# A change to a kernel

A Trainium2 kernel in Tile. Each change is traced through the code before it is run; then its result is given, and at the end why.

## The inputs

From the reference program:

~~~python
D_MODEL = 2048
BATCH = 1
SEQ = 256
DEPTH = 1
CHUNK = 64
PLE_DIM = 256
EPS = 1e-6
ATT_HEAD_DIM = 64
ATT_WIDTH = D_MODEL // 2
ATT_HEADS = ATT_WIDTH // ATT_HEAD_DIM
BAND_CHUNKS = 9
MAX_REL_DIST = 256
GLA_HEADS = 4
GLA_WIDTH = D_MODEL // 2
GLA_DV = GLA_WIDTH // GLA_HEADS
GLA_KEY_WIDTH = GLA_WIDTH // 2
GLA_DK = GLA_KEY_WIDTH // GLA_HEADS
GLA_GATE_RANK = 16
GLA_GATE_TAU = 16.0
MIX_WIDTH = ATT_WIDTH + GLA_WIDTH
IN_SPLITS = (ATT_WIDTH, ATT_WIDTH, ATT_WIDTH,
             GLA_KEY_WIDTH, GLA_KEY_WIDTH,
             GLA_WIDTH, GLA_WIDTH,
             GLA_GATE_RANK)
IN_PROJ_WIDTH = sum(IN_SPLITS)
D_FF = 5632
CONV_WIDTH = 3
HEAD_DIM = 64
A_Q_HEADS = 16
A_KV_HEADS = 4
A_GROUP = A_Q_HEADS // A_KV_HEADS
WINDOW = 128
B_HEADS = 16
BLOCK = 128
D_FF_2 = ((8 * D_MODEL // 3 + 255) // 256) * 256
A_Q_W = A_Q_HEADS * HEAD_DIM
A_KV_W = A_KV_HEADS * HEAD_DIM
B_W = B_HEADS * HEAD_DIM
IN_WIDTH = sum(IN_SPLITS_2)
_drawn_inputs = setup_inputs
def setup_inputs(seed=0):
    out = dict(first_inputs(seed))
    for name, value in second_inputs(seed + 1).items():
        if name != "x":
            out[name + "_2"] = value
    return out
def setup_inputs(seed=0):
    import zlib
    import numpy as np
    out = dict(_drawn_inputs(seed))
    spreads = {}
    factors = {'b_ffn_conv': 3.537,
     'norm_ple_w': 6.219,
     'norm_mix_g_2': 5.25,
     'sink_logits_2': 34.841,
     'norm_ffn_g_2': 4.071,
     'norm_final_g_2': 7.633}
    for name, (base, spread) in spreads.items():
        noise = np.random.default_rng([zlib.crc32(name.encode()), seed]).standard_normal(out[name].shape)
        drawn = base * np.exp(spread * noise) if base else spread * noise
        out[name] = __import__('jax').numpy.asarray(drawn.astype(out[name].dtype))
    for name, factor in factors.items():
        out[name] = (out[name] * factor).astype(out[name].dtype)
    return out
~~~

## The kernel

This version passes the check below. Parts that the changes do not touch are left out, as marked.

~~~python
import math
from collections import deque
from contextlib import ExitStack
import numpy as np
import concourse.bass as bass
from concourse import mybir
F32 = mybir.dt.float32
F32R = mybir.dt.float32r
I32 = mybir.dt.int32
AF = mybir.ActivationFunctionType
ALU = mybir.AluOpType
X = mybir.AxisListType.X
PSUM = bass.MemoryType.PSUM
P = 128
T = 256
D = 2048
KD = D // P
EPS = 1e-6
D_FF = 5632
KF = D_FF // P
HEADS = 16
HD = 64
GH = 4
DK = 128
DV = 256
CHUNK = 64
A_GROUP = 4
RANK = 16
TAU = 16.0
NEG = -3.0e38
AGAIN = "again"
LOG_SET = "natural_log_exp_and_others"
VEC = {}
# ... lines 34 to 42 left out
NVEC = _at
RAW = 7
HL = 4
AHEAD = 3
LIN = 4
class Src:
    def __init__(self, n):
        self.tile = [None] * n
        self.ready = [False] * n
class Chunk:
    def __init__(self, loads, view, n, needs, mm, before=None, after=None):
        self.loads, self.view, self.n, self.needs = loads, view, n, needs
        self.mm, self.before, self.after = mm, before, after
        self.raw = None
        self.pre_load = self.pre_split = None
        self.hi = self.lo = None
class Builder:
    def __init__(self, tc, ctx, a):
        self.tc, self.nc, self.ctx, self.a = tc, tc.nc, ctx, a
        self.chunks = []
        self.hot = []
        self.live_lin = 0
        self.chain_q = deque()
        self.slots = [None, None]
        self.gla_busy = True
        self.extra = []
        self.act_set = None
    def act(self, out, in_, func, **kw):
        if func in (AF.Exp, AF.Ln):
            if self.act_set != LOG_SET:
                self.nc.scalar.preload_act_table_set(LOG_SET)
                self.act_set = LOG_SET
        elif func not in (AF.Copy, AF.Identity, AF.Square, AF.Abs):
            self.act_set = func
        self.nc.scalar.activation(out, in_, func, **kw)
    def tt(self, out, a, b, op, eng=None):
        (eng or self.nc.vector).tensor_tensor(out, a, b, op)
    def stt(self, out, in0, scalar, in1, op0, op1, eng=None):
        (eng or self.nc.vector).scalar_tensor_tensor(
            out, in0=in0, scalar=scalar, in1=in1, op0=op0, op1=op1
        )
    def vec(self, name, k):
        at, n = VEC[name]
        return self.vecs[:, at + k:at + k + 1]
# ... lines 87 to 106 left out
    def until(self, cond, what):
        n = 0
        while not cond():
            self.step()
            n += 1
            assert n < 500, what
    def idle(self):
        return not (self.hot or self.extra or self.chain_q or any(self.slots))
    def load_ahead(self, upto):
        while self.loaded < min(len(self.chunks), upto):
            ch = self.chunks[self.loaded]
            if ch.pre_load:
                ch.pre_load()
            if ch.loads:
                ch.raw = self.raw_p.tile([P, 1024], F32, tag="raw", name="raw")
            for dst, src in ch.loads:
                self.nc.sync.dma_start(dst(ch.raw), src)
            self.loaded += 1
    def split(self, ch):
        if ch.pre_split:
            ch.pre_split()
        n = ch.n
        ch.hi = self.hl_p.tile([P, 1024], F32R, tag="hi", name="hi")
        ch.lo = self.hl_p.tile([P, 1024], F32R, tag="lo", name="lo")
        raw, shape = ch.view(ch.raw)
        for r, hi, lo in zip(raw, shape(ch.hi[:, :n]), shape(ch.lo[:, :n])):
            self.nc.scalar.copy(hi, r)
            self.nc.vector.tensor_tensor(lo, r, hi.bitcast(F32), ALU.subtract)
    def run(self):
        self.loaded = 0
        done = 0
# ... lines 138 to 151 left out
    def lin_tile(self):
        self.until(lambda: self.live_lin < LIN, bass.MemoryType.PSUM)
        self.live_lin += 1
        return self.lin_p.tile([P, 512], F32, tag="lin", name="lin")
    def job_t(self, w, k0, kn, cols, src, evac, before=None, resident=None, banks=None):
        ps = []
        for b in range(0, kn, 4):
            n = min(4, kn - b)
            r0 = (k0 + b) * P
            loads, view = [], None
            if isinstance(cols, tuple):
                runs = [(0, cols[0], P), (P, cols[1], P)]
                def view(raw, n=n):
                    r = raw[:, :n * 256].rearrange("p (k s m c) -> p k m s c", k=n, s=2, m=2)
                    return [r[:, :, m] for m in range(2)], lambda t: [
                        t.rearrange("p (k m s c) -> p k m s c", k=n, s=2, m=2)[:, :, m]
                        for m in range(2)]
            else:
                runs = [(0, cols, 256)]
                def view(raw, n=n):
                    if resident:
                        return [resident()[:, :, cols:cols + 256]], lambda t: [
                            t.rearrange("p (k m) -> p k m", k=n)]
                    return [raw[:, :n * 256]], lambda t: [t]
            for at, c, wd in () if resident else runs:
                loads.append((
                    lambda t, n=n, at=at, wd=wd: t[:, :n * 256].rearrange(
                        "p (k m) -> p k m", k=n)[:, :, at:at + wd],
                    w[r0:r0 + n * P, c:c + wd].rearrange("(k p) m -> p k m", p=P),
                ))
            def mm(ch, b=b, n=n):
                if b == 0 and banks:
                    ps.extend(banks())
                elif b == 0:
                    ps.extend([self.lin_tile(), self.lin_tile()])
                for m in range(2):
                    for lo in range(2):
                        wt = ch.lo if lo else ch.hi
                        for kk in range(n):
                            k = b + kk
                            at = kk * 256 + m * P
                            self.nc.tensor.matmul(
                                ps[m][:, T:] if lo else ps[m], lhsT=wt[:, at:at + P],
                                rhs=src.tile[k][:, :T] if lo else src.tile[k],
                                start=not lo and k == 0, stop=bool(lo) and k == kn - 1,
                                skip_group_check=True)
            after = None
            if b + n == kn:
                def after():
                    for m in range(2):
                        self.hot.append(evac(m, ps[m]))
            self.chunks.append(Chunk(
                loads, view, n * 256, [(src, b + kk) for kk in range(n)], mm,
                before=None if b else before, after=after))
    def overlap(self, at, n):
        c = self.chunks
        x, y = c[at:at + n], c[at + n:at + 2 * n]
        c[at:at + 2 * n] = x[:-1] + y[:-1] + x[-1:] + y[-1:]
    def job_v(self, w, c0, wd, src, evac):
        cn = 1024 // wd
        ps = []
        for kb in range(0, KD, cn):
            loads = [(
                lambda raw: raw.rearrange("p (k m) -> p k m", k=cn),
                w[kb * P:(kb + cn) * P, c0:c0 + wd].rearrange("(k p) m -> p k m", p=P),
            )]
            def mm(ch, kb=kb):
                if kb == 0:
                    ps.extend([self.lin_tile(), self.lin_tile()])
                for lo in range(2):
                    for t in range(2):
                        for kk in range(cn):
                            k = kb + kk
                            x = src.tile[k]
                            xh = x[:, t * P:(t + 1) * P]
                            xl = x[:, T + t * P:T + (t + 1) * P]
                            wt = (ch.lo if lo else ch.hi)[:, kk * wd:(kk + 1) * wd]
                            if not lo:
                                self.nc.tensor.matmul(
                                    ps[t][:, :wd], lhsT=xl, rhs=wt, start=k == 0, stop=False)
                            self.nc.tensor.matmul(
                                ps[t][:, :wd], lhsT=xh, rhs=wt, start=False,
                                stop=bool(lo) and k == KD - 1)
            after = None
            if kb + cn == KD:
                def after():
                    self.hot.append(evac(0, ps[0]))
                    self.hot.append(evac(1, ps[1]))
            self.chunks.append(Chunk(
                loads, lambda raw: ([raw], lambda t: [t]), 1024,
                [(src, kb + kk) for kk in range(cn)], mm, after=after))
    def free_lin(self):
        self.live_lin -= 1
    def joined(self, ps, n=P, out=None, free=True):
        b = self.tmp.tile([P, T], F32, tag="jb", name="jb")
        self.nc.scalar.copy(b[:n], ps[:n, T:])
        if out is None:
            out = self.tmp.tile([P, T], F32, tag="jo", name="jo")
        self.tt(out[:n], ps[:n, :T], b[:n], ALU.add)
        if free:
            self.free_lin()
        return out
    def scaled_in(self, src, k, pool, tag, x, w):
        t = pool.tile([P, 2 * T], F32R, tag=f"{tag}{k}", name=f"{tag}{k}", bufs=1)
        self.act(t[:, :T], x, AF.Copy, scale=w)
        self.stt(t[:, T:], x, w, t[:, :T].bitcast(F32), ALU.mult, ALU.subtract)
        src.tile[k] = t
        src.ready[k] = True
    def split_in(self, src, k, pool, tag, x):
        t = pool.tile([P, 2 * T], F32R, tag=tag, name=tag, bufs=1)
        self.nc.scalar.copy(t[:, :T], x)
        self.tt(t[:, T:], x, t[:, :T].bitcast(F32), ALU.subtract)
        src.tile[k] = t
        src.ready[k] = True
    def sum_squares(self, acc, x, first):
        g = self.nc.gpsimd
        if first:
            g.tensor_tensor(acc, x, x, ALU.mult)
        else:
            sq = self.tmp.tile([P, T], F32, tag="sq", name="sq")
            g.tensor_tensor(sq, x, x, ALU.mult)
            g.tensor_tensor(acc, acc, sq, ALU.add)
    def rstd(self, out, mean_of, n, dim, eng=None, ready=True):
        eng = eng or self.nc.vector
        m = self.tmp.tile([P, 258], F32, tag="rm", name="rm", bufs=1)[:, :n]
        t = self.tmp.tile([P, 258], F32, tag="rt", name="rt", bufs=1)[:, :n]
        y = self.tmp.tile([P, 258], F32, tag="ry", name="ry", bufs=1)[:, :n]
        mean_of(m)
        self.act(t, m, AF.Ln)
        self.act(y, t, AF.Exp, scale=-0.5)
        yield
        eng.tensor_tensor(t, y, y, ALU.mult)
        eng.tensor_tensor(t, t, m, ALU.mult)
        eng.tensor_scalar(t, t, scalar1=-0.5, scalar2=1.5, op0=ALU.mult, op1=ALU.add)
        eng.tensor_tensor(out, y, t, ALU.mult)
    def bank2(self, slot):
        return self.att_p.tile([P, 2, 512], F32, tag=f"c{slot}", name=f"c{slot}")
    def norm_sums(self, acc, ps, cols=False):
        n = 258 if cols else T
        self.nc.tensor.matmul(ps[:, :T], lhsT=self.ones, rhs=acc, start=True, stop=True)
        if cols:
            for t in range(2):
                self.nc.tensor.matmul(
                    ps[:, T + t:T + t + 1], lhsT=acc[:, t * P:(t + 1) * P], rhs=self.ones[:, 0:1],
                    start=True, stop=True, skip_group_check=True)
        return ps[:, :n]
    def mean_eps(self, ps, dim):
        def f(m):
            self.nc.vector.tensor_scalar(
                m, ps, scalar1=1.0 / dim, scalar2=EPS, op0=ALU.mult, op1=ALU.add)
        return f
    def norm(self, acc, cols=False, wait=0):
        for _ in range(wait):
            yield
        n = 258 if cols else T
        self.inv = None
        inv = self.const.tile([P, 258], F32, tag="inv", name="inv", bufs=2)
        ps = self.norm_sums(acc, self.bank2(1)[:, 0], cols)
        yield
        yield from self.rstd(inv[:, :n], self.mean_eps(ps, D), n, D)
        self.inv = inv
    def new_acc(self):
        return self.const.tile([P, T], F32, tag="acc", name="acc", bufs=1)
    def build(self):
        tc, nc, ctx, a = self.tc, self.nc, self.ctx, self.a
        pool = lambda n, **kw: ctx.enter_context(tc.tile_pool(name=n, **kw))
        self.const = pool("const", bufs=1)
        self.xa = pool("xa", bufs=1)
        self.gp = pool("gp", bufs=1)
        self.raw_p = pool("raw", bufs=RAW)
        self.hl_p = pool("hl", bufs=HL)
        self.tmp = pool("tmp", bufs=2)
        self.lin_p = pool("lin", bufs=LIN, space=PSUM)
        self.att_p = pool("att", bufs=1, space=PSUM)
        c = lambda name, shape, dt=F32: self.const.tile(shape, dt, tag=name, name=name)
        self.vecs = c("vecs", [P, NVEC])
        self.ones = c("ones", [P, P])
        self.ident = c("ident", [P, P])
        self.cum = c("cum", [P, P])
        self.suf = c("suf", [P, P])
        self.sink = c("sink", [P, HEADS])
        self.dist = c("dist", [P, 3 * P])
        self.block1()
        self.ffn("w_ffn_up", "w_ffn_down", conv=True)
        self.ple()
        self.block2()
        self.ffn("w_ffn_in_2", "w_ffn_down_2", conv=False)
        self.run()
        self.until(self.idle, "end")
        self.tail()
    def make_consts(self):
# ... lines 343 to 355 left out
        for i in range(3):
            b = slice(i * P, (i + 1) * P)
            di = self.tmp.tile([P, P], I32, tag="sq", name="di")
            g.iota(di, pattern=[[-1, P]], base=P * (i % 2), channel_multiplier=1)
            g.tensor_copy(d[:, b], di)
            if i % 2:
                g.affine_select(d[:, b], d[:, b], pattern=[[1, P]], compare_op=ALU.is_ge,
                                fill=-NEG, base=-1, channel_multiplier=-1)
            else:
                g.affine_select(d[:, b], d[:, b], pattern=[[-1, P]], compare_op=ALU.is_ge,
                                fill=-NEG, base=0, channel_multiplier=1)
    def block1(self):
# ... lines 368 to 372 left out
        es = ExitStack()
        self.s1 = es.enter_context(self.tc.tile_pool(name="s1", bufs=1))
        s1 = self.s1
        acc = self.new_acc()
        qg, kg, rg = [None] * GH, [None] * GH, [None] * 8
        vt = {}
        st = dict(lr=None, vg=0, va=[0, 0], qk=set(), gla=0, heads=0, zs=False)
        self.st = st
        xq = {}
        def load_x(i):
            def f():
                if i == 0:
                    nc.sync.dma_start(self.vecs, a["vecs"])
                xq[i] = s1.tile([P, 4, T], F32, tag="v4", name="x_in", bufs=4)
                nc.sync.dma_start(xq[i], a["xT"][:, 4 * i:4 * i + 4, :])
            return f
        def scale_x(i):
            def f():
                for k in range(4 * i, 4 * i + 4):
                    xk = xq[i][:, k % 4, :]
                    self.scaled_in(h, k, self.xa, "xa", xk, self.vec("norm_mix_w", k))
                nc.gpsimd.tensor_tensor(xq[i], xq[i], xq[i], ALU.mult)
                if i == 1:
                    nc.gpsimd.tensor_tensor(xq[0], xq[0], xq[1], ALU.add)
                if i == 3:
                    self.hot.append(first_norm())
            return f
        def first_norm():
            yield
            for i in range(2, 4):
                yield
                self.tt(xq[0], xq[0], xq[i], ALU.add)
            yield
            self.tt(xq[0][:, 0:2], xq[0][:, 0:2], xq[0][:, 2:4], ALU.add)
            self.tt(acc, xq[0][:, 0], xq[0][:, 1], ALU.add)
            yield
            yield from self.norm(acc, cols=True)
        def start():
            self.inv = None
            nc.scalar.preload_act_table_set(LOG_SET)
            self.act_set = LOG_SET
            self.make_consts()
            nc.gpsimd.dma_start(self.sink, a["sinks"])
            self.wup = s1.tile([RANK + 1, GH * DK], F32, tag="S", name="wup")
            nc.gpsimd.dma_start(self.wup[0:RANK, :], a["w_gla_gate_up"])
            nc.gpsimd.dma_start(self.wup[RANK:RANK + 1, :], a["b_gla_gate"])
            self.lr = s1.tile([RANK + 1, T], F32, tag="kt", name="lr")
            nc.gpsimd.memset(self.lr, 1.0)
        def evac_plain(dst, tag, bufs=1, done=None):
            def ev(m, ps, i0=0):
                while self.inv is None:
                    yield
                t = self.joined(ps)
                o = s1.tile([P, T], F32, tag=tag(m), name="qk", bufs=bufs)
                nc.gpsimd.tensor_tensor(o, t, self.inv[:, :T], ALU.mult)
                dst(m, o)
            return ev
        def put(lst, i0):
            def f(m, o):
                lst[i0 + m] = o
            return f
        for j in range(2):
            self.job_t(w_in, 0, KD, 3584 + 2 * j * P, h,
                       evac_plain(put(kg, 2 * j), lambda m, j=j: f"kg{2 * j + m}"),
                       before=start if j == 0 else None)
        for i in range(4):
            self.chunks[i].pre_load = load_x(i)
            self.chunks[i].pre_split = scale_x(i)
        for j in range(2):
            self.job_t(w_in, 0, KD, 3072 + 2 * j * P, h,
                       evac_plain(put(qg, 2 * j), lambda m, j=j: f"qg{2 * j + m}"))
        def ev_gate(m, ps):
            while self.inv is None:
                yield
            t = self.joined(ps, RANK)
            nc.gpsimd.tensor_tensor(self.lr[:RANK], t[:RANK], self.inv[:RANK, :T], ALU.mult)
            st["lr"] = True
        def gate_mm(ch):
            ps = self.lin_tile()
            for lo in range(2):
                wt = ch.lo if lo else ch.hi
                for k in range(KD):
                    nc.tensor.matmul(
                        ps[:RANK, T:] if lo else ps[:RANK, :],
                        lhsT=wt[:, k * RANK:(k + 1) * RANK],
                        rhs=h.tile[k][:, :T] if lo else h.tile[k], start=not lo and k == 0,
                        stop=bool(lo) and k == KD - 1, skip_group_check=True)
            self.hot.append(ev_gate(0, ps))
# ... lines 461 to 464 left out
        def ev_v(key, cnt):
            def ev(t, ps):
                while self.inv is None:
                    yield
                if key not in vt:
                    vt[key] = s1.tile([P, 2, 512], F32, tag="v4", name=key, bufs=4)
                self.act(vt[key][:, t, :], ps, AF.Copy, scale=self.inv[:, T + t:T + t + 1])
                self.free_lin()
                cnt()
            return ev
        def bump(k, i=None):
            def f():
                if i is None:
                    st[k] += 1
                else:
                    st[k][i] += 1
            return f
        for v in range(2):
            self.job_v(w_in, 4096 + 512 * v, 512, h, ev_v(f"vg{v}", bump("vg")))
        self.extra.append(self.gla(qg, kg, vt, st))
        for v in range(2):
            self.job_v(w_in, 2048 + 512 * v, 512, h, ev_v(f"va{v}", bump("va", v)))
        qa, ka = {}, {}
        def put2(d, i0):
            def f(m, o):
                d[i0 + m] = o
            return f
        for j in range(4):
            self.job_t(w_in, 0, KD, 2 * j * P, h,
                       evac_plain(put2(qa, 2 * j), lambda m: "qa", 4))
            self.job_t(w_in, 0, KD, 1024 + 2 * j * P, h,
                       evac_plain(put2(ka, 2 * j), lambda m: "ka", 4))
        for t in range(HEADS // 2):
            self.chain_q.append((
                lambda t=t: t in ka and t in qa and st["va"][t // 4] == 2,
                lambda i, t=t: self.band_heads(i, t, qa, ka, vt, y, st)))
        def ev_r(i0):
            def ev(m, ps):
                i = i0 + m
                t = self.joined(ps)
                tag = (f"qg{i}" if i < GH else f"kg{i - GH}")
                while st["gla"] <= (i % GH):
                    yield
                r = s1.tile([P, T], F32, tag=tag, name="r")
                nc.gpsimd.tensor_tensor(r, t, self.inv[:, :T], ALU.mult)
                while st["heads"] < HEADS or st["gla"] < GH:
                    yield
                og = vt[f"vg{i // 4}"][:, i % 2, (i // 2 % 2) * 256:(i // 2 % 2) * 256 + 256]
                self.act(r, r, AF.Silu)
                self.tt(r, r, og, ALU.mult, nc.gpsimd if i % 2 else None)
                yield
                self.put_y(y, 8 + i, r)
# ... lines 517 to 523 left out
        def open_x():
            self.until(lambda: not (self.hot or self.extra or any(self.slots)), "block 1")
            es.close()
            self.xp = self.ctx.enter_context(self.tc.tile_pool(name="xp", bufs=1))
            self.ft = self.ctx.enter_context(self.tc.tile_pool(name="ft", bufs=2))
            for k in range(KD):
                self.xr[k] = self.xp.tile([P, T], F32, tag=f"x{k}", name=f"x{k}")
                nc.gpsimd.dma_start(self.xr[k], a["xT"][:, k, :])
            acc2.append(self.new_acc())
        at = len(self.chunks)
# ... lines 534 to 538 left out
    def put_y(self, y, k, x):
        self.split_in(y, k, self.gp, f"g{k}", x)
    def add_res(self, k, ps):
        x = self.xr[k]
        t = self.tmp.tile([P, T], F32, tag="jo", name="jo")
        self.tt(t, ps[:, :T], x, ALU.add)
        self.tt(x, ps[:, T:], t, ALU.add)
        self.free_lin()
    def ev_res(self, k0, src, wname, pool, tag, acc):
        def ev(m, ps):
            k = k0 + m
            self.add_res(k, ps)
            yield AGAIN
            x = self.xr[k]
            self.scaled_in(src, k, pool, tag, x, self.vec(wname, k))
            self.sum_squares(acc(), x, k == 0)
            if k == KD - 1:
                self.inv = None
                self.hot.append(self.norm(acc(), wait=2))
            yield
        return ev
    def band_heads(self, slot, t, q, k, vt, y, st):
        nc, s1 = self.nc, self.s1
        bias = self.bias
        if t + 1 < HEADS // 2:
            self.load_bias(t + 1)
        ps = self.bank2(slot)
        for r in range(2):
            self.scores(ps[:, r], q[t], k[t], slice(r * HD, r * HD + HD))
        yield
        s = s1.tile([P, 2, 3 * P], F32, tag=f"s{slot}", name="s")
        self.stt(s, ps[:, :, :3 * P], HD ** -0.5, bias, ALU.mult, ALU.add)
        yield from self.softmax(s, s1, slot, None)
        yield
        pt = yield from self.transposed(s, s1, slot)
        yield
        v = vt[f"va{t // 4}"]
        hc = (2 * t % 8) * HD
        po = self.weighted(slot, [v[:, :, hc + r * HD:hc + r * HD + HD] for r in range(2)], pt)
        yield
        self.put_y(y, t, po)
        st["heads"] += 2
    def load_bias(self, t):
        self.bias = self.s1.tile([P, 2, 3 * P], F32, tag="bias", name="bias", bufs=2)
        self.nc.sync.dma_start(
            self.bias, self.a["band_bias"][2 * t:2 * t + 2].rearrange("h p c -> p h c"))
    def scores(self, ps, qt, kt, rows):
        self.nc.tensor.matmul(ps[:, 0:P], lhsT=qt[rows, 0:P], rhs=kt[rows, 0:P], start=True,
                              stop=True)
        self.nc.tensor.matmul(ps[:, P:3 * P], lhsT=qt[rows, P:T], rhs=kt[rows, :], start=True,
                              stop=True, skip_group_check=True)
    def softmax(self, s, pool, slot, sink):
        nc = self.nc
        neg = pool.tile([P, 2, 2], F32, tag=f"neg{slot}", name="neg")
        tot = pool.tile([P, 2, 2], F32, tag=f"tot{slot}", name="tot")
        part = (slice(0, P), slice(P, 3 * P))
        for q in range(2):
            nc.vector.reduce_max(neg[:, q], s[:, :, part[q]], axis=X, negate=sink is None)
        if sink is not None:
            sk = sink.unsqueeze(1).to_broadcast([P, 2, 2])
            es = pool.tile([P, 2, 2], F32, tag=f"es{slot}", name="es")
            self.tt(neg, neg, sk, ALU.max)
            nc.vector.tensor_scalar(neg, neg, scalar1=-1.0, scalar2=None, op0=ALU.mult)
            self.tt(es, neg, sk, ALU.add)
        yield AGAIN
        for q in range(2):
            for r in range(2):
                self.act(s[:, r, part[q]], s[:, r, part[q]], AF.Exp, bias=neg[:, q, r:r + 1],
                         accum_out=tot[:, q, r:r + 1])
        if sink is not None:
            self.act(es, es, AF.Exp)
        yield
        if sink is not None:
            self.tt(tot, tot, es, ALU.add)
        nc.vector.reciprocal(tot, tot)
        for q in range(2):
            n = part[q].stop - part[q].start
            self.tt(s[:, :, part[q]], s[:, :, part[q]],
                    tot[:, q].unsqueeze(2).to_broadcast([P, 2, n]), ALU.mult)
    def transposed(self, s, pool, slot):
        ps = self.bank2(slot)
        for r in range(2):
            for i in range(3):
                self.nc.tensor.transpose(ps[:, r, i * P:(i + 1) * P], s[:, r, i * P:(i + 1) * P],
                                         self.ident)
        yield
        pt = pool.tile([P, 2, 3 * P], F32, tag=f"pt{slot}", name="pt")
        self.nc.scalar.copy(pt, ps[:, :, :3 * P])
        return pt
    def weighted(self, slot, v, pt):
        po = self.bank2(slot)[:, 0]
        for t in range(2):
            for r in range(2):
                o = slice(r * HD, r * HD + HD)
                self.nc.tensor.matmul(
                    po[o, t * P:T], lhsT=v[r][:, t], rhs=pt[:, r, t * T:T + t * P],
                    start=t == 0, stop=t == 1, skip_group_check=True)
        return po[:, :T]
    def gla(self, qg, kg, vt, st):
        nc, s1 = self.nc, self.s1
# ... lines 639 to 644 left out
        for t in range(2):
# ... lines 646 to 649 left out
            e = s1.tile([P, 512], F32, tag="gsq", name="e")
# ... lines 651 to 653 left out
            l = s1.tile([P, 512], F32, tag=f"la{t}", name="la")
# ... lines 655 to 658 left out
        for h in range(GH):
# ... lines 660 to 666 left out
            bl = s1.tile([P, 8], F32, tag="bl", name="bl")
            eb = s1.tile([P, T], F32, tag="eb", name="eb")
            enb = s1.tile([P, T], F32, tag="enb", name="enb")
            ke = s1.tile([P, T], F32, tag="ke", name="ke")
# ... lines 671 to 694 left out
            kt = s1.tile([P, 2, P], F32, tag="kt", name="kt")
            at = s1.tile([P, 2, P], F32, tag="at", name="at")
# ... lines 697 to 711 left out
            sa = s1.tile([P, 3, DV], F32, tag="S", name="S")
# ... lines 713 to 732 left out
            sq = s1.tile([P, 512], F32, tag="gsq", name="sq")
# ... lines 734 to 743 left out
            rs = s1.tile([P, T], F32, tag="enb", name="rs")
# ... lines 745 to 749 left out
    def ffn(self, wu, wd, conv):
# ... lines 751 to 757 left out
        st = {}
        def conv_of(ps, j):
# ... lines 760 to 762 left out
            u = self.ft.tile([P, T], F32, tag="cu", name="cu")
# ... lines 764 to 767 left out
            o = self.ft.tile([P, T], F32, tag="co", name="co", bufs=4)
# ... lines 769 to 773 left out
        for si, (f0, fn) in enumerate(segs):
            g = Src(fn)
            def ev_gate(j0):
                def ev(m, ps):
                    o = yield from conv_of(ps, j0 + m)
                    gt = self.ft.tile([P, T], F32, tag="gt", name="gt", bufs=4)
                    self.act(gt, o, AF.Gelu_apprx_tanh if conv else AF.Silu)
                    st[j0 + m] = gt
                return ev
            def ev_val(j0, g=g, f0=f0):
                def ev(m, ps):
                    o = yield from conv_of(ps, KF + j0 + m)
                    j = j0 + m
                    gt = st.pop(j)
                    self.tt(gt, gt, o, ALU.mult, nc.gpsimd if conv else None)
                    self.put_y(g, j - f0, gt)
                return ev
# ... lines 791 to 797 left out
            def ev_down(k0, final=final):
                def ev(m, ps):
                    self.add_res(k0 + m, ps)
                    yield
                return ev
# ... lines 803 to 812 left out
                    def before():
                        acc.append(self.new_acc())
                        self.acc_f = acc[0]
                        if conv:
                            self.open_ple()
                self.job_t(down, f0, fn, 2 * j * P, g, ev, before=before)
            self.overlap(at, fn // 4)
    def open_ple(self):
        self.es_ple = ExitStack()
        pool = self.es_ple.enter_context(self.tc.tile_pool(name="pw", bufs=1))
        self.w_ple = pool.tile([P, 2, D], F32, tag="w_ple", name="w_ple")
        for k in range(2):
            self.nc.sync.dma_start(
                self.w_ple[:, k], self.a["w_ple_proj"][k * P:(k + 1) * P, :])
    def ple(self):
# ... lines 828 to 830 left out
        st = {}
# ... lines 832 to 834 left out
        def start():
            for k in range(2):
                p = self.tmp.tile([P, T], F32, tag="jb", name="p_in")
                nc.gpsimd.dma_start(p, a["pT"][:, k, :])
                self.split_in(pt, k, self.xp, f"pt{k}", p)
            accs.append(self.new_acc())
            accs.append(self.ft.tile([P, T], F32, tag="accb", name="accb", bufs=1))
        def ev_gate(k0):
            def ev(m, ps):
                while self.inv is None:
                    yield
                t = self.joined(ps)
                u = self.ft.tile([P, T], F32, tag="cu", name="cu")
                nc.gpsimd.tensor_tensor(u, t, self.inv[:, :T], ALU.mult)
                yield
                gt = self.ft.tile([P, T], F32, tag="gt", name="gt", bufs=4)
                self.act(gt, u, AF.Sigmoid)
                st[k0 + m] = gt
            return ev
        def ev_proj(k0):
            def ev(m, ps):
                k = k0 + m
                t = self.joined(ps, free=False)
                while k not in st:
                    yield
                x = self.xr[k]
                gt = st.pop(k)
                self.tt(t, t, gt, ALU.mult)
                self.tt(x, x, t, ALU.add)
                self.sum_squares(accs[0], x, k == 0)
                yield
                self.act(x, x, AF.Copy, scale=self.vec("final_norm_w", k))
                self.scaled_in(h2, k, self.gp, "g", x, self.vec("norm_mix_g_2", k))
                self.sum_squares(accs[1], x, k == 0)
                if k == KD - 1:
                    self.inv = None
                    self.hot.append(self.norm_between(accs))
            return ev
        def two_banks(slot):
            def f():
                b = self.bank2(slot)
                return [b[:, 0], b[:, 1]]
            return f
        at = len(self.chunks)
# ... lines 879 to 885 left out
    def norm_between(self, accs):
        nc = self.nc
        inv = self.const.tile([P, 258], F32, tag="inv", name="inv", bufs=2)
        i1 = self.ft.tile([P, T], F32, tag="inv1", name="inv1", bufs=1)
        m1 = self.ft.tile([P, 258], F32, tag="m1", name="m1", bufs=1)
        for _ in range(2):
# ... lines 892 to 896 left out
        def both(m):
            self.mean_eps(p1, D)(m1)
            nc.vector.tensor_scalar(m, m1, scalar1=EPS, scalar2=None, op0=ALU.mult)
            self.stt(m, p2, 1.0 / D, m, ALU.mult, ALU.add)
        yield from self.rstd(inv, both, 258, D)
        self.inv = inv
        yield
        yield from self.rstd(i1, lambda m: nc.vector.tensor_copy(m, m1[:, :T]), T, D)
        for k in range(KD):
            nc.gpsimd.tensor_tensor(self.xr[k], self.xr[k], i1, ALU.mult)
            if k % 2:
                yield
    def block2(self):
        nc, a = self.nc, self.a
        h = self.h_mix
        w = a["w_in_2"]
        es, es2 = ExitStack(), ExitStack()
        ya, yb = Src(8), Src(8)
        st = dict(va=0, vb=0, ha=0, hb=0, gates=0)
        self.st2 = st
        qa, ka, qb, kb, vt = {}, {}, {}, {}, {}
        box = {}
        def start():
            self.es_ple.close()
            s2 = es.enter_context(self.tc.tile_pool(name="s2", bufs=1))
            self.s2 = s2
        def evac(dst, i0, tag, bufs, scale=None):
            def ev(m, ps):
                while self.inv is None:
                    yield
                t = self.joined(ps)
                o = self.s2.tile([P, T], F32, tag=tag, name="qk", bufs=bufs)
                if scale is None:
                    nc.gpsimd.tensor_tensor(o, t, self.inv[:, :T], ALU.mult)
                else:
                    self.stt(o, t, scale, self.inv[:, :T], ALU.mult, ALU.mult)
                dst[i0 + m] = o
            return ev
        def ev_v(key, wd, cnt):
            def ev(t, ps):
                while self.inv is None:
                    yield
                if key not in vt:
                    vt[key] = self.s2.tile([P, 2, wd], F32, tag=key, name=key)
                self.act(vt[key][:, t, :], ps[:, :wd], AF.Copy, scale=self.inv[:, T + t:T + t + 1])
                self.free_lin()
                st[cnt] += 1
            return ev
        at = len(self.chunks)
        self.job_t(w, 0, KD, 1024, h, evac(ka, 0, "ka", 2), before=start)
        self.job_v(w, 1280, 256, h, ev_v("va", 256, "va"))
        self.overlap(at, 4)
        for i in (0, 2, 8, 10):
            self.job_t(w, 0, KD, (i * HD, (i + 4) * HD), h, evac(qa, i, "q", 4))
        for t in range(HEADS // 2):
            i = [hh if hh % 8 < 4 else hh - 4 for hh in (2 * t, 2 * t + 1)]
            self.chain_q.append((
                lambda i=i: i[1] in qa and len(ka) == 2 and st["va"] == 2,
                lambda s, t=t, i=i: self.window_heads(
                    s, t, [qa[j] for j in i], ka, vt, ya, st)))
        for v in range(2):
            self.job_v(w, 1536 + 2048 + 512 * v, 512, h, ev_v(f"vb{v}", 512, "vb"))
        for j in range(4):
            self.job_t(w, 0, KD, 1536 + 2 * j * P, h, evac(qb, 2 * j, "q", 4))
            self.job_t(w, 0, KD, 2560 + 2 * j * P, h,
                       evac(kb, 2 * j, "kb", 4, HD ** -0.5))
        for t in range(HEADS // 2):
            self.chain_q.append((
                lambda t=t: t in qb and t in kb and st["vb"] == 4,
                lambda s, t=t: self.stick_heads(s, t, qb, kb, vt, yb, st)))
        ga, mg = {}, Src(KD)
        ga_w, gb_w = 4608, 6656
        def ev_ga(k0, d):
            def ev(m, ps):
                k = k0 + m
                while st["gates"] == 4:
                    yield
                st["gates"] += 1
                t = self.joined(ps)
                u = self.ft.tile([P, T], F32, tag="gt", name="u", bufs=4)
                nc.gpsimd.tensor_tensor(u, t, self.inv[:, :T], ALU.mult)
                yield
                while st["hb"] < HEADS:
                    yield
                self.act(u, u, AF.Sigmoid)
                d[k] = u
            return ev
        def ev_ba(k0, d):
            def ev(m, ps):
                k = k0 + m
                o = self.ft.tile([P, T], F32, tag="co", name="ya", bufs=4)
                self.joined(ps, out=o)
                yield
                while k not in d:
                    yield
                self.tt(o, o, d.pop(k), ALU.mult, nc.gpsimd)
                st["gates"] -= 1
                box[k] = o
            return ev
        def ev_bb(k0, d):
            def ev(m, ps):
                k = k0 + m
                t = self.joined(ps)
                while k not in d:
                    yield
                self.tt(t, t, d.pop(k), ALU.mult)
                st["gates"] -= 1
                while k not in box:
                    yield
                self.tt(t, t, box.pop(k), ALU.add)
                self.split_in(mg, k, self.mgp, f"m{k}", t)
            return ev
        def close_att():
            self.until(lambda: st["hb"] == HEADS, "block 2")
            es.close()
            self.mgp = es2.enter_context(self.tc.tile_pool(name="mg", bufs=1))
# ... lines 1013 to 1027 left out
        acc = []
        at = len(self.chunks)
        for j in range(KD // 2):
            self.job_t(a["w_out_2"], 0, KD, 2 * j * P, mg,
                       self.ev_res(2 * j, h2, "norm_ffn_g_2", self.xa, "xa", lambda: acc[0]),
                       before=(lambda: acc.append(self.new_acc())) if j == 0 else None)
        self.overlap(at, 4)
        self.close_mg = es2.close
    def window_heads(self, slot, t, q, ka, vt, y, st):
        nc, s2 = self.nc, self.s2
        kv = 2 * t // A_GROUP
        rows = slice((kv % 2) * HD, (kv % 2) * HD + HD)
        s = s2.tile([P, 2, 3 * P], F32, tag=f"s{slot}", name="s")
        ps = self.bank2(slot)
        for r in range(2):
            slope = float(np.float32(2.0) ** np.float32(-8.0 * (2 * t + r + 1) / HEADS))
            nc.gpsimd.tensor_scalar(s[:, r], self.dist, scalar1=-slope, scalar2=None,
                                    op0=ALU.mult)
            self.scores(ps[:, r], q[r], ka[kv // 2], rows)
        yield
        self.stt(s, ps[:, :, :3 * P], HD ** -0.5, s, ALU.mult, ALU.add)
        yield from self.softmax(s, s2, slot, self.sink[:, 2 * t:2 * t + 2])
        yield
        pt = yield from self.transposed(s, s2, slot)
        yield
        po = self.weighted(slot, [vt["va"][:, :, kv * HD:(kv + 1) * HD]] * 2, pt)
        yield
        self.split_in(y, t, self.xa, f"xa{t}", po)
        st["ha"] += 2
    def stick_heads(self, slot, t, q, k, vt, y, st):
        nc, s2 = self.nc, self.s2
        z = self.bank2(slot)
        for r in range(2):
            rows = slice(r * HD, r * HD + HD)
            nc.tensor.matmul(z[:, r, 0:T], lhsT=k[t][rows, 0:P], rhs=q[t][rows, :], start=True,
                             stop=True)
            nc.tensor.matmul(z[:, r, T:3 * P], lhsT=k[t][rows, P:T], rhs=q[t][rows, P:T],
                             start=True, stop=True, skip_group_check=True)
        z = z[:, :, :3 * P]
        yield
        l = s2.tile([P, 2, 3 * P], F32, tag=f"s{slot}", name="l")
        lf = s2.tile([P, 2, 3 * P], F32, tag=f"pt{slot}", name="lf")
        self.act(l, z, AF.Abs)
        self.act(l, l, AF.Exp, scale=-1.0)
        self.act(l, l, AF.Ln, bias=1.0)
        yield
        self.stt(lf, z, 0.0, l, ALU.max, ALU.add)
        self.stt(l, z, 0.0, l, ALU.min, ALU.subtract)
        def causal(x):
            for i in (0, 2):
                d = x[:, :, i * P:(i + 1) * P]
                nc.gpsimd.affine_select(
                    d, d, pattern=[[0, 2], [1, P]], compare_op=ALU.is_ge, fill=0.0, base=-1,
                    channel_multiplier=-1)
        causal(lf)
        yield
        su = self.bank2(slot)
        for r in range(2):
            nc.tensor.matmul(su[:, r, 0:T], lhsT=self.suf, rhs=lf[:, r, 0:T], start=True,
                             stop=False, skip_group_check=True)
            nc.tensor.matmul(su[:, r, P:T], lhsT=self.ones, rhs=lf[:, r, T:], start=False,
                             stop=True, skip_group_check=True)
            nc.tensor.matmul(su[:, r, T:3 * P], lhsT=self.suf, rhs=lf[:, r, T:], start=True,
                             stop=True, skip_group_check=True)
        yield
        self.tt(l, l, su[:, :, :3 * P], ALU.subtract)
        yield AGAIN
        self.act(l, l, AF.Exp)
        causal(l)
        yield
        v = vt[f"vb{t // 4}"]
        hc = (2 * t % 8) * HD
        po = self.weighted(slot, [v[:, :, hc + r * HD:hc + r * HD + HD] for r in range(2)], l)
        yield
        self.split_in(y, t, self.xa, f"xa{8 + t}", po)
        st["hb"] += 2
    def ev_final(self, k0):
        def ev(m, ps):
            k = k0 + m
            self.add_res(k, ps)
            x = self.xr[k]
            self.sum_squares(self.acc_f, x, k == 0)
            self.act(x, x, AF.Copy, scale=self.vec("norm_final_g_2", k))
            yield
        return ev
    def tail(self):
        nc = self.nc
        for _ in self.norm(self.acc_f):
            pass
        for k in range(KD):
            x = self.xr[k]
            self.tt(x, x, self.inv[:, :T], ALU.mult, nc.gpsimd if k % 3 == 2 else None)
            nc.sync.dma_start(self.a["outT"][:, k, :], x)
        self.close_mg()
def host_layout(inputs):
    g = {k: np.asarray(v) for k, v in inputs.items()}
    col = lambda v: v.reshape(-1, P).T
    out = {
        "xT": np.ascontiguousarray(g["x"][0].reshape(T, KD, P).transpose(2, 1, 0)),
        "pT": np.ascontiguousarray(g["p"][0, 0].reshape(T, 2, P).transpose(2, 1, 0)),
    }
    parts = {
        "norm_mix_w": g["norm_mix_w"][0], "norm_ffn_w": g["norm_ffn_w"][0],
        "norm_ple_w": g["norm_ple_w"][0], "final_norm_w": g["final_norm_w"],
        "norm_mix_g_2": g["norm_mix_g_2"][0], "norm_ffn_g_2": g["norm_ffn_g_2"][0],
        "norm_final_g_2": g["norm_final_g_2"], "gla_norm_w": g["gla_norm_w"][0],
        "conv0": g["w_ffn_conv"][0, 0], "conv1": g["w_ffn_conv"][0, 1],
        "conv2": g["w_ffn_conv"][0, 2], "b_ffn_conv": g["b_ffn_conv"][0],
    }
    out["vecs"] = np.ascontiguousarray(np.concatenate([col(parts[n]) for n in VEC], axis=1))
    out["sinks"] = np.ascontiguousarray(
        np.broadcast_to(g["sink_logits_2"][0][None, :], (P, HEADS)))
    rev = g["att_rel_bias"][0][:, ::-1]
    band = np.empty((HEADS, P, 3 * P), np.float32)
    for p in range(P):
        band[:, p, P:] = rev[:, P - p:P - p + 2 * P]
    band[:, :, :P] = band[:, :, 2 * P:]
    band[:, :CHUNK, CHUNK:P] = NEG
    band[:, :CHUNK, 2 * P + CHUNK:] = NEG
    out["band_bias"] = band
    w_in = g["w_in"][0]
    out["w_gate"] = np.ascontiguousarray(
        w_in[:, 6144:].reshape(KD, P, RANK).transpose(1, 0, 2).reshape(P, KD * RANK))
    out["w_gla_gate_up"] = g["w_gla_gate_up"][0]
    out["b_gla_gate"] = g["b_gla_gate"]
    for n in ("w_in", "w_out", "w_ffn_up", "w_ffn_down", "w_ple_gate", "w_ple_proj", "w_in_2",
              "w_branch_a_2", "w_branch_b_2", "w_out_2", "w_ffn_in_2", "w_ffn_down_2"):
        out[n] = g[n][0]
    return out
def build(nc, shapes):
    import concourse.tile as tile
    a = {n: nc.dram_tensor(f"in_{n}", s, F32, kind="ExternalInput").ap()
         for n, s in shapes.items()}
    a["outT"] = nc.dram_tensor("outT", [P, KD, T], F32, kind="ExternalOutput").ap()
    with tile.TileContext(nc) as tc:
        with ExitStack() as ctx:
            ctx.enter_context(tc.manual_schedule())
            Builder(tc, ctx, a).build()
def kernel(**inputs):
    import concourse.bacc as bacc
    from concourse.bass_utils import run_bass_kernel_spmd
    arrays = host_layout(inputs)
    nc = bacc.Bacc("TRN2", target_bir_lowering=False, num_devices=1)
    build(nc, {n: list(v.shape) for n, v in arrays.items()})
    r = run_bass_kernel_spmd(nc, [{f"in_{n}": v for n, v in arrays.items()}], core_ids=[0])
    o = r.results[0]["outT"]
    return np.ascontiguousarray(o.transpose(2, 1, 0).reshape(1, T, D))
~~~

## The check

Each version is built for the chip and then run in the instruction-level simulator with its race detector on. The run must end, and the outputs must be finite and agree with the reference within bounds. A version can fail by a data race, a semaphore race, a deadlock, NaN or inf, wrong values, a read of memory that it has not written, or a refusal by the build. The simulator fills memory that was never written with NaN and refuses most reads of bytes that still belong to an earlier tile. Tile gives a tile its slot at its first write; tiles of one tag take their slots in the order in which the code first writes them, while other ready work may be reordered; a deadlock over slots is found when the kernel is built.

## Change 1, to the kernel above

~~~diff
--- before.py
+++ after.py
@@ -376,7 +376,7 @@
         acc = self.new_acc()
         qg, kg, rg = [None] * GH, [None] * GH, [None] * 8
         vt = {}
-        st = dict(lr=None, vg=0, va=[0, 0], qk=set(), gla=0, heads=0, zs=False)
+        st = dict(lr=None, vg=0, va=[0, 0], qk=set(), gla=0, heads=0, scored=0)
         self.st = st
         xq = {}
         def load_x(i):
@@ -418,9 +418,9 @@
             nc.gpsimd.dma_start(self.wup[RANK:RANK + 1, :], a["b_gla_gate"])
             self.lr = s1.tile([RANK + 1, T], F32, tag="kt", name="lr")
             nc.gpsimd.memset(self.lr, 1.0)
-        def evac_plain(dst, tag, bufs=1, done=None):
-            def ev(m, ps, i0=0):
-                while self.inv is None:
+        def evac_plain(dst, tag, bufs=1, room=None):
+            def ev(m, ps):
+                while self.inv is None or not (room is None or room(m)):
                     yield
                 t = self.joined(ps)
                 o = s1.tile([P, T], F32, tag=tag(m), name="qk", bufs=bufs)
@@ -489,11 +489,13 @@
             def f(m, o):
                 d[i0 + m] = o
             return f
+        def room(i0):
+            return lambda m: i0 + m < st["scored"] + 4
         for j in range(4):
             self.job_t(w_in, 0, KD, 2 * j * P, h,
-                       evac_plain(put2(qa, 2 * j), lambda m: "qa", 4))
+                       evac_plain(put2(qa, 2 * j), lambda m: "qa", 4, room(2 * j)))
             self.job_t(w_in, 0, KD, 1024 + 2 * j * P, h,
-                       evac_plain(put2(ka, 2 * j), lambda m: "ka", 4))
+                       evac_plain(put2(ka, 2 * j), lambda m: "ka", 4, room(2 * j)))
         for t in range(HEADS // 2):
             self.chain_q.append((
                 lambda t=t: t in ka and t in qa and st["va"][t // 4] == 2,
@@ -565,6 +567,7 @@
         ps = self.bank2(slot)
         for r in range(2):
             self.scores(ps[:, r], q[t], k[t], slice(r * HD, r * HD + HD))
+        st["scored"] += 1
         yield
         s = s1.tile([P, 2, 3 * P], F32, tag=f"s{slot}", name="s")
         self.stt(s, ps[:, :, :3 * P], HD ** -0.5, bias, ALU.mult, ALU.add)
@@ -600,7 +603,7 @@
             self.tt(neg, neg, sk, ALU.max)
             nc.vector.tensor_scalar(neg, neg, scalar1=-1.0, scalar2=None, op0=ALU.mult)
             self.tt(es, neg, sk, ALU.add)
-        yield AGAIN
+        yield
         for q in range(2):
             for r in range(2):
                 self.act(s[:, r, part[q]], s[:, r, part[q]], AF.Exp, bias=neg[:, q, r:r + 1],
@@ -912,7 +915,7 @@
         w = a["w_in_2"]
         es, es2 = ExitStack(), ExitStack()
         ya, yb = Src(8), Src(8)
-        st = dict(va=0, vb=0, ha=0, hb=0, gates=0)
+        st = dict(va=0, vb=0, ha=0, hb=0, gates=0, wscored=0, sscored=0)
         self.st2 = st
         qa, ka, qb, kb, vt = {}, {}, {}, {}, {}
         box = {}
@@ -920,9 +923,13 @@
             self.es_ple.close()
             s2 = es.enter_context(self.tc.tile_pool(name="s2", bufs=1))
             self.s2 = s2
-        def evac(dst, i0, tag, bufs, scale=None):
+        def q_room(n):
+            return n < 4 + ((0, 0, 0, 2, 4, 4, 4, 6, 8)[st["wscored"]] + st["sscored"])
+        def k_room(n):
+            return n < 4 + st["sscored"]
+        def evac(dst, i0, tag, bufs, scale=None, room=None, n0=0):
             def ev(m, ps):
-                while self.inv is None:
+                while self.inv is None or not (room is None or room(n0 + m)):
                     yield
                 t = self.joined(ps)
                 o = self.s2.tile([P, T], F32, tag=tag, name="qk", bufs=bufs)
@@ -946,8 +953,9 @@
         self.job_t(w, 0, KD, 1024, h, evac(ka, 0, "ka", 2), before=start)
         self.job_v(w, 1280, 256, h, ev_v("va", 256, "va"))
         self.overlap(at, 4)
-        for i in (0, 2, 8, 10):
-            self.job_t(w, 0, KD, (i * HD, (i + 4) * HD), h, evac(qa, i, "q", 4))
+        for n, i in enumerate((0, 2, 8, 10)):
+            self.job_t(w, 0, KD, (i * HD, (i + 4) * HD), h,
+                       evac(qa, i, "q", 4, None, q_room, 2 * n))
         for t in range(HEADS // 2):
             i = [hh if hh % 8 < 4 else hh - 4 for hh in (2 * t, 2 * t + 1)]
             self.chain_q.append((
@@ -957,9 +965,9 @@
         for v in range(2):
             self.job_v(w, 1536 + 2048 + 512 * v, 512, h, ev_v(f"vb{v}", 512, "vb"))
         for j in range(4):
-            self.job_t(w, 0, KD, 1536 + 2 * j * P, h, evac(qb, 2 * j, "q", 4))
+            self.job_t(w, 0, KD, 1536 + 2 * j * P, h, evac(qb, 2 * j, "q", 4, None, q_room, 8 + 2 * j))
             self.job_t(w, 0, KD, 2560 + 2 * j * P, h,
-                       evac(kb, 2 * j, "kb", 4, HD ** -0.5))
+                       evac(kb, 2 * j, "kb", 4, HD ** -0.5, k_room, 2 * j))
         for t in range(HEADS // 2):
             self.chain_q.append((
                 lambda t=t: t in qb and t in kb and st["vb"] == 4,
@@ -1044,6 +1052,7 @@
             nc.gpsimd.tensor_scalar(s[:, r], self.dist, scalar1=-slope, scalar2=None,
                                     op0=ALU.mult)
             self.scores(ps[:, r], q[r], ka[kv // 2], rows)
+        st["wscored"] += 1
         yield
         self.stt(s, ps[:, :, :3 * P], HD ** -0.5, s, ALU.mult, ALU.add)
         yield from self.softmax(s, s2, slot, self.sink[:, 2 * t:2 * t + 2])
@@ -1064,6 +1073,7 @@
             nc.tensor.matmul(z[:, r, T:3 * P], lhsT=k[t][rows, P:T], rhs=q[t][rows, P:T],
                              start=True, stop=True, skip_group_check=True)
         z = z[:, :, :3 * P]
+        st["sscored"] += 1
         yield
         l = s2.tile([P, 2, 3 * P], F32, tag=f"s{slot}", name="l")
         lf = s2.tile([P, 2, 3 * P], F32, tag=f"pt{slot}", name="lf")
@@ -1105,19 +1115,34 @@
         def ev(m, ps):
             k = k0 + m
             self.add_res(k, ps)
+            yield AGAIN
             x = self.xr[k]
-            self.sum_squares(self.acc_f, x, k == 0)
+            if k < KD - 2:
+                self.sum_squares(self.acc_f, x, k == 0)
+            else:
+                sq = self.tmp.tile([P, T], F32, tag="sq", name="sq")
+                self.act(sq, x, AF.Square)
+                self.last_sq.append(sq)
+            yield AGAIN
             self.act(x, x, AF.Copy, scale=self.vec("norm_final_g_2", k))
-            yield
+            if k == 0:
+                self.nc.scalar.preload_act_table_set(LOG_SET)
+                self.act_set = LOG_SET
+                self.last_sq = []
         return ev
     def tail(self):
         nc = self.nc
-        for _ in self.norm(self.acc_f):
+        ps = self.bank2(1)[:, 0, :T]
+        sums = [self.acc_f] + self.last_sq
+        for i, sq in enumerate(sums):
+            nc.tensor.matmul(ps, lhsT=self.ones, rhs=sq, start=i == 0, stop=i == len(sums) - 1)
+        inv = self.const.tile([P, 258], F32, tag="inv", name="inv", bufs=2)[:, :T]
+        for _ in self.rstd(inv, self.mean_eps(ps, D), T, D):
             pass
         for k in range(KD):
             x = self.xr[k]
-            self.tt(x, x, self.inv[:, :T], ALU.mult, nc.gpsimd if k % 3 == 2 else None)
-            nc.sync.dma_start(self.a["outT"][:, k, :], x)
+            self.tt(x, x, inv, ALU.mult, nc.gpsimd if k % 3 == 2 else None)
+            (nc.scalar if k % 2 else nc.sync).dma_start(self.a["outT"][:, k, :], x)
         self.close_mg()
 def host_layout(inputs):
     g = {k: np.asarray(v) for k, v in inputs.items()}
~~~

### Trace

1. Hunks in order.
- `st` in `block1`: `zs` replaced by the counter `scored`.
- `evac_plain`: a `room(m)` wait before `joined`, holding the `lin` bank longer.
- `room(i0)` on tags `qa`, `ka` (4 slots each).
- `band_heads`: `scored += 1` after the score matmuls.
- `softmax`: `yield AGAIN` becomes `yield`; tags `neg`, `tot`, `es`, `s`.
- `block2`: counters `wscored`, `sscored`; `q_room`, `k_room`; tags `q`, `kb` (4 slots each).
- `window_heads`, `stick_heads`: counter increments.
- `ev_final`: two `yield AGAIN`; k = 14, 15 square on ScalarE into tag `sq`; table preload and `last_sq = []` at k = 0.
- `tail`: three accumulating matmuls into bank 0 of `c1`, a new `inv` tile, output DMAs alternating `nc.sync` and `nc.scalar`.

2. Is `zs` still read? `gla` receives `st`, and its lines 639 to 749 are mostly left out. No printed line reads `st["zs"]`, so no finding can be drawn. `step` and `run` are also left out.

3. Block 1 room: can the wait last for ever? Tile n = `i0 + m` passes when n < `scored` + 4. Tiles 0 to 3 pass at `scored` = 0. Tile 4 (j = 2) needs `scored` ≥ 1, given by chain 0, which needs `0 in ka and 0 in qa` and `st["va"][0] == 2`, all from earlier jobs. Tile 5 needs chain 1 scored. Tile 7 needs `scored` ≥ 4, chains 0 to 3, which use tiles 0 to 3 only. The `qa` and `ka` jobs of j = 2 can hold all four `lin` banks while waiting. `band_heads` takes its PSUM from `bank2`, and `lin_tile` keeps calling `step` through `until`, so the chains need no `lin` bank to advance. Tile n follows tile n − 4 in its tag, and chain n − 4 has traced its only reads (`scores`) by then.

4. `q_room` in the window phase. Write order of tag `q`: n = 0..7 is `qa` 0, 1, 2, 3, 8, 9, 10, 11. Readers from `hh if hh % 8 < 4 else hh - 4`: t0 [0,1], t1 [2,3], t2 [0,1], t3 [2,3], t4 [8,9], t5 [10,11], t6 [8,9], t7 [10,11]. Tiles 0, 1 are finished after t2 (`wscored` = 3, table value 2), tiles 2, 3 after t3 (value 4), tiles 8, 9 after t6 (index 7, value 6), tiles 10, 11 after t7 (index 8, value 8). n = 4, 5 need n < 6, so `wscored` = 3; n = 6, 7 need `wscored` = 4. Chains t0 to t3 use only n = 0..3. The tuple has nine entries and `wscored` ends at 8, in range.

5. `q_room` and `k_room` in the stick phase. `qb` 0, 1 are n = 8, 9: n < 10 at `wscored` = 7. `qb` 2, 3 are n = 10, 11: n < 12 at `wscored` = 8. `qb` 4 is n = 12 and needs `sscored` ≥ 1; `qb` 7 is n = 15 and needs `sscored` ≥ 4. `kb` 4 needs `sscored` ≥ 1, `kb` 7 needs 4. Stick chain t reads `q[t]`, `k[t]` only in the `z` matmuls above the increment. Chain 3 needs `qb` 3, `kb` 3 and `st["vb"] == 4`, none waiting on `sscored`. Worst bank use: `qa` n = 4..7 hold four `lin` banks until t3 has scored; t0 to t3 need `ka` and `va`, evacuated by earlier jobs. The counts match each slot's last reader.

6. `softmax`. The changed yield alters only where the generator resumes. `neg`, `tot`, `es` and `s` carry `{slot}` in their tags, and `act` tracks the table set at each call, so interleaving with another chain changes neither operands nor the preload logic.

7. `last_sq`: is it set before the first append? It is assigned at the end of the k = 0 evacuation and appended at k = 14, 15. Seven jobs of matmuls lie between, and `lin_tile` blocks above `LIN` = 4 banks, freed in `add_res`. The k = 0 generator has only two unconditional yields after `add_res`, so it ends long before job 7 evacuates. `acc_f` gets `first` at k = 0 and sums k = 0..13.

8. Tag `sq` has `bufs=2` from `tmp`. `sum_squares` at k = 1..13 takes a tile, writes it and reads it on GpSimd, two instructions that wait only on `x`. k = 14 takes the slot after that of k = 12, k = 15 after k = 13. Both then stay live until the `tail` matmuls: two tiles, two slots. Does a third `sq` tile come in that span? `tail` calls `rstd` (tags `rm`, `rt`, `ry`), and not `sum_squares`. If `overlap` reorders jobs, it swaps chunks of a pair as `x[:-1] + y[:-1] + x[-1:] + y[-1:]`, so x still finishes before y. k = 13 therefore allocates before k = 14, and no GpSimd `sq` tile is queued behind the two held ones.

9. Square against scale. `self.act(sq, x, AF.Square)` reads `x` before `self.act(x, x, AF.Copy, scale=...)` overwrites it, in trace order within one generator; Tile records that dependency, as it does for the GpSimd read at k < 14. `add_res` writes `x` ahead of both. Operands are fp32 SBUF [128, 256], legal for ScalarE. `act` leaves `act_set` alone for Square and Copy. The Trainium skill, "ScalarE: Activation LUTs", warns that a function missing from the active set gives wrong values silently, and states that a compiler pass normally places the load. It also lists cheap functions as filler in every set; `scaled_in` and `stick_heads` already run Copy and Abs under `LOG_SET`.

10. Can a Silu follow the preload? k = 0 of the final down projection needs every `g` tile of the last segment, each produced from a `gt` after its Silu, so all Silu calls are traced earlier. `act_set` stays `LOG_SET`, and `Ln`, `Exp` in `rstd` follow the preload on the ScalarE queue.

11. `tail` matmuls. `ps` is [128, 256] fp32, 1 KiB of one bank. i = 0 has `start=True`, i = 1 neither flag, i = 2 `stop=True`, same region each time. By the Trainium skill, "PSUM — Partial Sum Buffer", the first matmul clears the written-bits and overwrites, and later ones add. The sum is ones^T(`acc_f` + sq14 + sq15), all 16 k. `mean_eps` reads exactly those 256 columns. `inv[:, :T]` is written by the last `tensor_tensor` of `rstd` before any multiply reads it.

12. Output DMAs. fp32 to fp32, no cast, so ScalarE's HWDGE queue is legal. Each k writes its own `outT[:, k, :]` from `xr[k]` after that tile's multiply; the destinations are disjoint. No new tag appears, so space is unchanged.

13. No step led to a failure in the printed lines. The riskiest new access is the pair of `sq` tiles held until `tail` in a two-slot tag; `if k < KD - 2:` keeps later GpSimd allocations out, and the `tail` matmuls release both. The room waits resolve by steps 3 to 5. Remaining risk sits in omitted lines (`step`, `gla`). The forecast is a pass.

Verdict before the run: it passes the check (chance of passing: 82 in 100).

### Result

The version passed the check.

## Why change 1 passed

A near version deadlocked:

~~~text
DeadlockException: Deadlock detected!
Tile qk_2360 (needed by I-2361, InstTensorTensor from kernel.py::427) is waiting for a slot of tag 'qa' of pool 's1' (bufs=4); all of that tag's slots are held by qk_1794, qk_2072, qk_2078, qk_2354.
Tile jo_2501 (needed by I-2502, InstTensorTensor from kernel.py::79) is waiting for a slot of tag 'jo' (without tag= or offset=, a tile's tag is its name) of pool 'tmp' (bufs=2); all of that tag's slots are held by jo_2358, jo_2495.
[cut]
~~~

From that version to this one (the hunks that bear on the fault; 6 others are left out):

~~~diff
--- before.py
+++ after.py
@@ -377,5 +377,5 @@
         qg, kg, rg = [None] * GH, [None] * GH, [None] * 8
         vt = {}
-        st = dict(lr=None, vg=0, va=[0, 0], qk=set(), gla=0, heads=0, zs=False)
+        st = dict(lr=None, vg=0, va=[0, 0], qk=set(), gla=0, heads=0, scored=0)
         self.st = st
         xq = {}
@@ -419,7 +419,7 @@
             self.lr = s1.tile([RANK + 1, T], F32, tag="kt", name="lr")
             nc.gpsimd.memset(self.lr, 1.0)
-        def evac_plain(dst, tag, bufs=1, done=None):
-            def ev(m, ps, i0=0):
-                while self.inv is None:
+        def evac_plain(dst, tag, bufs=1, room=None):
+            def ev(m, ps):
+                while self.inv is None or not (room is None or room(m)):
                     yield
                 t = self.joined(ps)
@@ -490,9 +490,11 @@
                 d[i0 + m] = o
             return f
+        def room(i0):
+            return lambda m: i0 + m < st["scored"] + 4
         for j in range(4):
             self.job_t(w_in, 0, KD, 2 * j * P, h,
-                       evac_plain(put2(qa, 2 * j), lambda m: "qa", 4))
+                       evac_plain(put2(qa, 2 * j), lambda m: "qa", 4, room(2 * j)))
             self.job_t(w_in, 0, KD, 1024 + 2 * j * P, h,
-                       evac_plain(put2(ka, 2 * j), lambda m: "ka", 4))
+                       evac_plain(put2(ka, 2 * j), lambda m: "ka", 4, room(2 * j)))
         for t in range(HEADS // 2):
             self.chain_q.append((
@@ -566,4 +568,5 @@
         for r in range(2):
             self.scores(ps[:, r], q[t], k[t], slice(r * HD, r * HD + HD))
+        st["scored"] += 1
         yield
         s = s1.tile([P, 2, 3 * P], F32, tag=f"s{slot}", name="s")
~~~

The weak place is tag `qa` (4 slots, 8 tiles). A slot is freed only after `self.scores(ps[:, r], q[t], k[t], ...)` in `band_heads` has read it. The deciding rule comes from the check and the message: a tile gets its slot at its first write, so that write waits for a freed slot, and the safe order is to trace it after the readers of the tile four places earlier. `i0 + m < st["scored"] + 4`, with `st["scored"] += 1` placed after the score matmuls, enforces this. The wait stands before `self.joined(ps)`, so no `jo` slot is held meanwhile.

The near version lacks that wait. `qk_2360`, written by `nc.gpsimd.tensor_tensor(o, t, self.inv[:, :T], ALU.mult)`, found all four `qa` slots held. Its input `t`, likely `jo_2358`, stayed live, and `jo_2495` held the other slot, so `jo_2501` got neither `jo` slot. The cut message does not close the cycle. Likely the freeing scores waited for work queued behind the stalled `joined`. No program was built, so nothing reached a chip.

The original kernel also lacks the wait. Likely its `yield AGAIN` in `softmax` paced the chains so the scores came early enough: the count of six left-out hunks matches the six `block2`, `window_heads` and `stick_heads` hunks, which suggests that the near version already has the changed yield, and its other edits, `ev_final` and `tail`, come after block 1. Its diff against the original is not printed. `step` is left out, and that edit alone is not run.

The trace in hindsight. Step 3 decided it: tile n waits until chain n − 4 has scored, and the chains need no `lin` bank. Step 13 ranked `sq` as riskiest; the near run points to `qa`. Step 6 missed that the changed yield likely makes the wait necessary.

False steps: step 5, "hold four `lin` banks until t3 has scored": n = 4, 5 pass at `wscored` = 3, after t2, so only two banks wait for t3. Step 8, "wait only on `x`": the add also reads `acc` and `sq`.

Steps 3, 6, 7, 8 and 10 rested on left-out `step`, `run` or `ffn` lines. The pass settles `zs`, `last_sq` and the `sq` slots. Square under `LOG_SET` on a chip is not run.

To carry over. When a change alters the yields of generators that interleave producers and consumers, check each tag with fewer slots than tiles. The safe order has the write of tile n traced after the last reader of tile n − bufs, with the wait placed before any slot is taken that the work up to that reader needs.
